# A change to a kernel

A Trainium2 kernel in raw Bass. Each change is traced through the code before it is run; then its result is given, and at the end why.

## The inputs

From the reference program:

~~~python
D_MODEL = 1024
BATCH = 1
SEQ = 256
DEPTH = 2
GRID_W = 64
CTX_LEN = 256
HEAD_DIM = 64
ROPE_THETA = 10000.0
NORM_EPS = 1e-6
NEG_INF = -1e30
A_HEADS = 4
A_KV_HEADS = 2
WINDOW = 128
A_BLOCK = 128
SSD_HEADS = 4
SSD_HEAD_DIM = 64
SSD_GROUPS = 2
SSD_STATE = 64
SSD_CHUNK = 128
SSD_CONV = 4
LRU_WIDTH = 256
LRU_BLOCKS = 4
LRU_BLOCK_DIM = LRU_WIDTH // LRU_BLOCKS
LRU_CONV = 4
LRU_C = 8.0
D_HEADS = 4
D_KV_HEADS = 2
Q_BLOCK = 128
N_EXPERTS = 64
N_EXPERT_GROUPS = 8
TOPK_GROUPS = 4
TOP_K = 8
EXPERT_HIDDEN = 256
SHARED_HIDDEN = 256
ROUTED_SCALE = 2.5
MOE_BLOCK = 128
A_Q = A_HEADS * HEAD_DIM
A_KV = A_KV_HEADS * HEAD_DIM
SSD_INNER = SSD_HEADS * SSD_HEAD_DIM
SSD_BC = SSD_GROUPS * SSD_STATE
SSD_CONV_CH = SSD_INNER + 2 * SSD_BC
D_Q = D_HEADS * HEAD_DIM
D_KV = D_KV_HEADS * HEAD_DIM
IN_SPLITS = (A_Q, A_KV, A_KV,
             SSD_INNER, SSD_INNER, SSD_BC, SSD_BC, SSD_HEADS, SSD_HEADS,
             LRU_WIDTH, LRU_WIDTH,
             D_Q, D_KV, D_KV)
~~~

The reference program's inputs, by name, type and shape:

~~~text
x: float32 [1, 256, 1024]
c: float32 [1, 1024]
ctx: float32 [1, 256, 1024]
c_ctx: float32 [1024]
w_ada: float32 [2, 1024, 6144]
b_ada: float32 [2, 6144]
g_mix_pre: float32 [2, 1024]
g_mix_post: float32 [2, 1024]
g_ffn_pre: float32 [2, 1024]
g_ffn_post: float32 [2, 1024]
w_in: float32 [2, 1024, 2312]
w_out: float32 [2, 1024, 1024]
a_sink: float32 [2, 4]
ssd_conv_w: float32 [2, 4, 512]
ssd_conv_b: float32 [2, 512]
ssd_dt_bias: float32 [2, 2, 4]
ssd_a_log: float32 [2, 2, 4]
ssd_d: float32 [2, 4]
ssd_norm: float32 [2, 256]
lru_conv_w: float32 [2, 4, 256]
lru_conv_b: float32 [2, 256]
lru_w_a: float32 [2, 2, 4, 64, 64]
lru_b_a: float32 [2, 2, 256]
lru_w_i: float32 [2, 2, 4, 64, 64]
lru_b_i: float32 [2, 2, 256]
lru_lambda: float32 [2, 2, 256]
d_q_norm: float32 [2, 64]
d_k_norm: float32 [2, 64]
router_w: float32 [2, 1024, 64]
router_bias: float32 [2, 64]
exp_w_gate: float32 [2, 64, 1024, 256]
exp_w_up: float32 [2, 64, 1024, 256]
exp_w_down: float32 [2, 64, 256, 1024]
sh_w_gate: float32 [2, 1024, 256]
sh_w_up: float32 [2, 1024, 256]
sh_w_down: float32 [2, 256, 1024]
~~~

## The kernel

This version passes the check below. Parts that the changes do not touch are left out, as marked.

~~~python
from contextlib import ExitStack
import concourse.bass as bass
from concourse import mybir
F32 = mybir.dt.float32
BF16 = mybir.dt.bfloat16
I32 = mybir.dt.int32
U32 = mybir.dt.uint32
ALU = mybir.AluOpType
ACT = mybir.ActivationFunctionType
AX = mybir.AxisListType.X
P = 128
DM = 1024
SEQ = 256
CTX = 256
T = CTX + SEQ
NT = T // P
# ... lines 17 to 19 left out
NE = 64
TOPK = 8
HID = 256
SLOTS = 64
# ... lines 24 to 28 left out
LRU_C = 8.0
C_A, C_Z, C_XBC, C_DT, C_LRU, C_D = 0, 512, 768, 1280, 1288, 1800
# ... lines 31 to 37 stand in the diff
for _n, _w in CONST:
    COFF[_n] = _o
    _o += _w
CKEEP = COFF["triS"]
def build(nc, I, out):
    ctx = ExitStack()
    with ctx:
        arena = ctx.enter_context(nc.sbuf_tensor("arena", [P, 53200], F32))
# ... lines 46 to 51 left out
        def at(off, *shape):
            n = 1
            for s in shape:
                n *= s
            v = arena[:, off:off + n]
            if len(shape) == 1:
                return v
            names = "abcd"[:len(shape)]
            return v.rearrange("p (" + " ".join(names) + ") -> p " + " ".join(names),
                               **{k: s for k, s in zip(names[1:], shape[1:])})
        def at16(off, *shape):
            n = 1
            for s in shape:
                n *= s
            v = arena[:, off:off + (n + 1) // 2].bitcast(BF16)
            if len(shape) == 1:
                return v
            names = "abcd"[:len(shape)]
            return v.rearrange("p (" + " ".join(names) + ") -> p " + " ".join(names),
                               **{k: s for k, s in zip(names[1:], shape[1:])})
# ... lines 72 to 76 left out
        rPROJ = region(9284)
        rXC = region(2048)
        rXT = region(1536)
        rC = region(CKEEP)
# ... lines 81 to 83 left out
        rMisc = region(300)
        X = at(rX, NT, DM)
        H = at(rH, NT, DM)
# ... lines 87 to 89 left out
        ring = [rRING + 6144 * k for k in range(3)]
# ... lines 91 to 117 left out
        PTB = [at(rPROJ + 5152 + 1536 + 512 * k, 512) for k in range(2)]
        JUNK = at(rXC, DM)
        OTMP = [at(rXC + 1024 + 512 * k, 512) for k in range(2)]
        IDENT = at(rC + COFF["ident"], P)
        TRIU = at(rC + COFF["triU"], P)
        TRIL = at(rC + COFF["triL"], P)
        IOTA = at(rC + COFF["iota"], P)
# ... lines 125 to 130 stand in the diff
        SSDN = at(o, 256); o += 256
        GQK = at(o, 6, HD); o += 384
        RW = at(o, 8, NE); o += 512
        RB = at(o, NE); o += 64
# ... lines 135 to 162 left out
        MX = at(o + 236, 3, 4)
        CT2 = CT
# ... lines 165 to 170 stand in the diff
        SEL = at(o, NT, NE); o += 256
        TOP = at(o, NT, NG, 8); o += 256
        MR = at(o, NT, NE); o += 256
        CI = at(o, NT, NE); o += 256
        GG = at(o, NT, NE); o += 256
        KV = at16(o, NT, NE, 3); o += 384
# ... lines 177 to 181 left out
        CNT = at(o, NE); o += 64
        NB = at(o, NE); o += 64
        PEND = at(o, NE); o += 64
        PST = at(o, NE); o += 64
        LE = at(o, NE); o += 64
# ... lines 187 to 213 stand in the diff
        SGT = at(rMOD + 1536, T)
        assert o <= rXT + 1536
        KV_DVE = 4
        DG = at(rHT, NT, TOPK - KV_DVE, P)
        YK = [at(rRING + 8192 * k, TOPK, DM) for k in range(2)]
# ... lines 219 to 225 stand in the diff
            s = ctx.enter_context(nc.semaphore(name))
            sems.append(s)
            return s
        sp_land = [sem(f"sp_land{k}") for k in range(3)]
# ... lines 230 to 246 left out
        pool_hr = sem("pool_hr")
        pool_g = [sem("pool_g0"), sem("pool_g1")]
        pool_s = [sem("pool_s0"), sem("pool_s1")]
        pool_go = sem("pool_go")
# ... lines 251 to 273 left out
        pe_rk = sem("pe_rk")
        pe_row = sem("pe_row")
# ... lines 276 to 282 stand in the diff
        pe_pv = sem("pe_pv")
        a_ss = sem("a_ss")
# ... lines 285 to 303 left out
        a_pt = sem("a_pt")
        a_so = sem("a_so")
# ... lines 306 to 312 stand in the diff
        a_fs = sem("a_fs")
        v_q = sem("v_q")
        v_ada = sem("v_ada")
        v_m64 = sem("v_m64")
# ... lines 317 to 322 stand in the diff
        v_u = sem("v_u")
        v_ld = sem("v_ld")
# ... lines 325 to 343 left out
        v_sel = sem("v_sel")
        v_eb = sem("v_eb")
# ... lines 346 to 351 stand in the diff
        v_yk = sem("v_yk")
        v_dg = sem("v_dg")
# ... lines 354 to 373 left out
        with nc.Block() as block:
            @block.sync
            def _(sp):
                for t in range(2):
                    sp.dma_start(X[:, t, :], I["ctx"][0, t * P:(t + 1) * P, :]).then_inc(sp_land[0], 16)
                    sp.dma_start(X[:, 2 + t, :], I["x"][0, t * P:(t + 1) * P, :]).then_inc(sp_land[0], 16)
                sp.dma_start(at(rC, CKEEP), I["consts"][:, 0:CKEEP]).then_inc(sp_land[1], 16)
                sp.dma_start(CRAW, I["consts"][:, CKEEP:CW].rearrange("p (a b) -> p a b", a=3)).then_inc(sp_land[1], 16)
                sp.dma_start(HC[:, 0, :], I["c_ctx"].rearrange("(p c) -> p c", c=8)).then_inc(sp_land[2], 16)
                sp.dma_start(HC[:, 1, :], I["c"][0].rearrange("(p c) -> p c", c=8)).then_inc(sp_land[2], 16)
                sp.wait_ge(sp_land[0], 64)
            @block.scalar
            def _(act):
                act.wait_ge(sp_land[2], 32)
                act.activation(SILC, HC.rearrange("p s c -> p c s"), ACT.Silu).then_inc(a_z, 1)
                act.wait_ge(a_z, 1)
            @block.vector
            def _(dve):
                dve.wait_ge(sp_land[1], 32)
                dve.tensor_copy(IDB, IDENT).then_inc(v_q, 1)
# ... lines 394 to 411 left out
        for l in range(DEPTH):
          last = l == DEPTH - 1
          TS = (2, 3) if last else (0, 1, 2, 3)
          NTS = len(TS)
          T0 = TS[0]
# ... lines 417 to 424 left out
          with nc.Block() as block:
            @block.sync
            def _(sp):
# ... lines 428 to 430 left out
                for n in range(N_STATIC):
# ... lines 432 to 434 left out
                    if n < P_PROJ:
                        sp.dma_start(at(ring[k], 8, 512), w_ada[:, :, n * 512:(n + 1) * 512]).then_inc(sp_land[k], 16)
                    elif n == P_PROJ:
                        sp.dma_start(at(ring[k], 8, 264)[:, :, 0:256], w_in[:, :, C_Z:C_Z + 256]).then_inc(sp_land[k], 16)
                        sp.dma_start(at(ring[k], 8, 264)[:, :, 256:264], w_in[:, :, C_DT:C_DT + 8]).then_inc(sp_land[k], 16)
                    elif n < P_ADA2:
                        c0 = (C_LRU, C_XBC, C_A, C_D)[n - P_PROJ - 1]
                        sp.dma_start(at(ring[k], 8, 512), w_in[:, :, c0:c0 + 512]).then_inc(sp_land[k], 16)
                    elif n < P_OUT:
                        w, c0 = ada2_width[n - P_ADA2], 2 * DM + 768 * (n - P_ADA2)
                        sp.dma_start(at(ring[k], 8, w), w_ada[:, :, c0:c0 + w]).then_inc(sp_land[k], 16)
                    elif n < P_SH:
                        sp.dma_start(at(ring[k], 8, 512), w_out[:, :, (n - P_OUT) * 512:(n - P_OUT + 1) * 512]).then_inc(sp_land[k], 16)
                    else:
                        w = at(ring[k], 2, 8, HID)
                        sp.dma_start(w[:, 0], lay("sh_w_gate", l).rearrange("(p c) n -> p c n", c=8)).then_inc(sp_land[k], 16)
                        sp.dma_start(w[:, 1], lay("sh_w_up", l).rearrange("(p c) n -> p c n", c=8)).then_inc(sp_land[k], 16)
                        sp.dma_start(at(ring[k] + 4096, 2, DM), lay("sh_w_down", l).rearrange("(c p) n -> p c n", c=2)).then_inc(sp_land[k], 16)
                eg = I["exp_w_gate"].rearrange("l e k n -> (l e) k n")
# ... lines 454 to 467 stand in the diff
                    sp.sem_inc(sp_go, 1)
                    sp.wait_ge(pe_gu, used + 1)
                    sp.sem_inc(sp_go, 1)
                    load_up(i * 3 + (3 + u), u)
                    sp.wait_ge(pe_dn, used + 1)
                    sp.sem_inc(sp_go, 1)
# ... lines 474 to 483 left out
                for k in range(3):
                    sp.wait_ge(sp_land[k], base_land[k] + 48 * ((NE - 1 - k) // 3 + 1))
                pairs = sp.value_load(NPR[0:1, 0:1], min_val=1, max_val=MAXB // 2 + 1)
                for u in range(2):
                    sp.wait_ge(pool_s[u], pairs * 16 + 16)
                sp.wait_ge(pe_dn, pairs * 2 + 1)
                sp.sem_inc(sp_go, 1)
                sp.wait_ge(pe_gu, pairs * 2 + 2)
# ... lines 492 to 497 left out
            def _(pool):
# ... lines 499 to 505 left out
                if last:
                    pool.memset(QKV["D"][:, 0:T0, 0:256], 0.0).then_inc(pool_dq, 1)
# ... lines 508 to 544 left out
                for j in range(4):
                    rows = RAD2[32 * j:32 * j + 2]
                    pool.dma_start(raw[j], rows[:, 0:960].rearrange("s (n w) -> s n w", n=5)).then_inc(pool_raw, 16)
                    pool.dma_start(raw_end[j], rows[:, 960:1024]).then_inc(pool_raw, 16)
# ... lines 549 to 555 left out
                pool.wait_ge(v_yn, NTS)
# ... lines 557 to 559 left out
                pool.wait_ge(v_x, NTS)
                pool.dma_start(MOD[:, 2, S0:], row_bcast(fin[3][S0:])).then_inc(pool_gate2, 16)
# ... lines 562 to 590 stand in the diff
                        pool.indirect_dma_start(out=yrows, out_offset=bass.IndirectOffsetOnAxis(ap=SIXS[u], axis=0),
# ... lines 592 to 599 stand in the diff
                pool.dma_reset(all_sems)
            @block.scalar
            def _(act):
                EPSC = COLS[:, 4:5]
                def out_of_transposes(base, tiles):
                    for j in range(2 * len(tiles)):
                        act.wait_ge(pe_tr, base + j + 1)
                        t, hh = tiles[j // 2], j % 2
                        act.activation(HT[:, 4 * hh:4 * hh + 4, tile_of(t)],
                                       bank[j % 2 if base else 6 + j % 2][:, :].rearrange("p (c n) -> p c n", c=4), ACT.Copy).then_inc(a_tr, 1)
                for t in range(NT):
                    act.activation(H[:, t, :], X[:, t, :], ACT.Square, accum_out=SS[:, t:t + 1]).then_inc(a_ss, 1)
                act.wait_ge(a_ss, 4)
                act.activation(SSTD, SS, ACT.Sqrt, bias=EPSC, scale=1.0 / DM).then_inc(a_ss, 1)
                r = 0
                for name, rows, pat in (("lru_conv_w", 8, "j (k p) -> (j k) p"), ("lru_conv_b", 2, "(k p) -> k p"),
# ... lines 616 to 619 left out
                    act.dma_start(PR[r:r + rows, :], lay(name, l).rearrange(pat, p=P)[0:rows]).then_inc(act_pr, 16)
# ... lines 621 to 629 left out
                for d in range(2):
                    for gi, name in enumerate(("lru_w_a", "lru_w_i")):
                        src = lay(name, l)[d].rearrange("(k two) i j -> two i k j", two=2)
                        for half in range(2):
                            dst = BD[64 * half:64 * half + 64, 4 * d + 2 * gi:4 * d + 2 * gi + 2, 64 * half:64 * half + 64]
                            act.dma_start(dst, src[half]).then_inc(act_par, 16)
                            n += 1
                for dst, src in ((DTB, lay("ssd_dt_bias", l).rearrange("d h -> (d h)")),
# ... lines 638 to 640 left out
                    act.dma_start(dst, row_bcast(src)).then_inc(act_par, 16)
# ... lines 642 to 734 left out
                for j in range(6):
                    act.wait_ge(pe_qk, j + 1)
                    q0 = 0 if j % 3 == 2 else K0
                    act.activation(QT["AD"[j // 3]][:, j % 3, q0:], bank[4 + j % 4][:, q0:], ACT.Copy).then_inc(a_qk, 1)
                for u in range(NU + 2):
# ... lines 740 to 750 left out
                    if u >= 2:
# ... lines 752 to 756 left out
                        act.activation(PTB[w % 2][:, 0:nk], bank[2 + w % 2][:, 0:nk], ACT.Copy).then_inc(a_pt, 1)
                for i, t in enumerate(TS):
# ... lines 759 to 764 left out
                    act.activation(SSTD[:, t:t + 1], SSO[:, t:t + 1], ACT.Sqrt, bias=EPSC, scale=1.0 / DM).then_inc(a_so, 1)
                    act.wait_ge(v_x, i + 1)
                    act.activation(H[:, t, :], X[:, t, :], ACT.Square, accum_out=SS[:, t:t + 1]).then_inc(a_ss, 1)
                    act.wait_ge(a_ss, 6 + 2 * i)
                    act.activation(SSTD[:, t:t + 1], SS[:, t:t + 1], ACT.Sqrt, bias=EPSC, scale=1.0 / DM).then_inc(a_ss, 1)
                out_of_transposes(8, TS)
                act.wait_ge(pe_rt, 1)
                act.activation(SGT[0:64, K0:], bank[0][0:64, K0:], ACT.Sigmoid).then_inc(a_rt, 1)
                for k in range(2):
                    act.wait_ge(pe_sh, 2 * k + 1)
# ... lines 775 to 804 stand in the diff
                for i, t in enumerate(TS):
# ... lines 806 to 808 left out
                    act.activation(H[:, 0, :], YS[:, t, :], ACT.Square, accum_out=SS[:, t:t + 1]).then_inc(a_fs, 1)
                act.wait_ge(a_fs, NTS)
                act.activation(SSTD[:, T0:], SS[:, T0:], ACT.Sqrt, bias=EPSC, scale=1.0 / DM).then_inc(a_fs, 1)
            @block.tensor
            def _(pe):
                def transposes(base, tiles):
                    for j in range(2 * len(tiles)):
                        t, hh = tiles[j // 2], j % 2
                        pe.wait_ge(v_h, base // 2 + j // 2 + 1)
                        if base + j >= 2:
                            pe.wait_ge(a_tr, base + j - 1)
                        for q in range(4):
                            c = 4 * hh + q
                            src = H[:, t, c:DM:8] if base else H[:, t, c * P:(c + 1) * P]
# ... lines 823 to 843 left out
                pe.transpose(bank[5][:, 0:66], PR[0:66, :], IDENT[0:66, 0:66]).then_inc(pe_pc, 1)
# ... lines 845 to 1015 left out
                def shared_down(j):
                    t, hf = TS[j // 2], j % 2
                    if j >= 2:
                        pe.wait_ge(a_sd, j - 1)
                    for k in range(2):
                        ins = pe.matmul(bank[2 + hf][:, :], SHT[:, k, tile_of(t)], wd[:, k, hf * 512:(hf + 1) * 512], start=(k == 0), stop=(k == 1))
                    ins.then_inc(pe_sd, 1)
# ... lines 1023 to 1041 left out
                pe.transpose(bank[0][0:1, 0:P], EB[:, 0:1], IDENT).then_inc(pe_row, 1)
                pe.sem_inc(pe_gu, 1)
                pe.sem_inc(pe_dn, 1)
                for j in range(NTS - 1, NTS + 1):
                    shared_down(j)
                pe.wait_ge(v_tab, 1)
# ... lines 1048 to 1074 stand in the diff
                    pe.wait_ge(sp_land[k], e * 16 + (base_land[k] + 48 - 16 * k))
                def down(b_par, k):
                    wv = at(ring[k] + 4096, 2, DM)
                    for c in range(2):
                        for cg in range(2):
                            ins = pe.matmul(bank[2 + b_par][64 * cg:64 * cg + 64, :], HIDT[b_par][:, c, :], wv[:, c, cg * 512:(cg + 1) * 512],
# ... lines 1081 to 1098 stand in the diff
                        up(0, k, range(8), True)
# ... lines 1100 to 1110 stand in the diff
                            pe.wait_ge(v_hid, b + 1)
                            up(1 - u, k, range(5, 6), False)
# ... lines 1113 to 1116 left out
                        with pe.Else():
                            with pe.If(slot == 1):
# ... lines 1119 to 1125 stand in the diff
                        pe.wait_ge(a_y, b + 1)
                        with pe.If(slot_now == 0):
# ... lines 1128 to 1134 left out
                pe.wait_ge(v_hid, pairs * 2 + 1)
                pe.sem_inc(pe_go, 1)
                pe.wait_ge(a_y, pairs * 2 + 2)
                pe.sem_inc(pe_go, 1)
# ... lines 1139 to 1148 left out
            def _(dve):
# ... lines 1150 to 1156 left out
                for t in range(NT):
                    dve.tensor_scalar(H[:, t, :], X[:, t, :], RSTD[:, t:t + 1], None, ALU.mult).then_inc(v_h, 1)
# ... lines 1159 to 1285 left out
                for i, t in enumerate(TS):
# ... lines 1287 to 1300 left out
                    ds = slice(dirs[0], dirs[-1] + 1)
# ... lines 1302 to 1365 left out
                for i, t in enumerate(TS):
# ... lines 1367 to 1371 left out
                    for hf in range(2):
# ... lines 1373 to 1375 left out
                        ins = dve.tensor_tensor(X[:, t, c], X[:, t, c], OTMP[hf], ALU.add)
                    ins.then_inc(v_x, 1)
                    dve.wait_ge(a_ss, 7 + 2 * i)
                    link(dve.reciprocal(RSTD[:, t:t + 1], SSTD[:, t:t + 1]))
                    dve.wait_ge(pool_mod2, 32)
# ... lines 1381 to 1386 stand in the diff
                dve.memset(BASE, 0.0).then_inc(v_pcl, 1)
                dve.memset(TAB, NE - 1).then_inc(v_pcl, 1)
                dve.wait_ge(v_pcl, 6)
                link(dve.tensor_scalar(KV[:, :, :, 0], KV[:, :, :, 0], COLS[:, 0:1], None, ALU.add))
                for t in range(NT):
                    link(dve.memset(KV[:, t, :, 1], float(P * t)))
                dve.wait_ge(pe_rtt, 1)
                sc, bi, sel, gr, ci, gg = (v[:, T0:] for v in (SC, BI, SEL, GR, CI, GG))
                dve.tensor_copy(sc, bank[1][:, 64 * T0:256].rearrange("p (t e) -> p t e", t=NTS)).then_inc(v_sc, 1)
# ... lines 1396 to 1419 left out
                dve.tensor_copy(SELB[:, T0:], sel).then_inc(v_sel, 1)
# ... lines 1421 to 1439 left out
                dve.tensor_scalar(EB[:, 0:1], EB[:, 1:2], float(NE - 1), None, ALU.min).then_inc(v_eb, 1)
# ... lines 1441 to 1445 left out
                link(dve.tensor_scalar(NBH[0:1, :], PEND[0:1, NE - 1:NE], 0.5, 0.25, ALU.mult, ALU.add))
                link(dve.tensor_copy(NPR, NBH[0:1, :]))
                dve.wait_ge(pe_row, 1)
                dve.tensor_copy(TAB[0:1, 0:P], bank[0][0:1, 0:P]).then_inc(v_tab, 1)
# ... lines 1450 to 1481 stand in the diff
                link(dve.tensor_scalar(wsum, wsum, ROUTED_SCALE, None, ALU.mult))
                link(dve.tensor_tensor(sc, sc, wsum.unsqueeze(2).broadcast_to([P, NTS, NE]), ALU.mult))
                for t in TS:
                    for k in range(TOPK):
                        link(dve.scalar_tensor_tensor(out=LE, in0=CI[:, t, :], scalar=float(k + 1), in1=SC[:, t, :],
                                                      op0=ALU.is_equal, op1=ALU.mult, accum_out=WK[:, t, k:k + 1]))
                for t in TS:
# ... lines 1489 to 1518 stand in the diff
                        dve.wait_ge(a_sd, 2 * NTS)
# ... lines 1520 to 1528 left out
                dve.wait_ge(a_fs, NTS + 1)
                link(dve.reciprocal(RSTD[:, T0:], SSTD[:, T0:]))
                dve.wait_ge(pool_gate2, 16)
                for t in TS:
                    link(dve.scalar_tensor_tensor(out=YS[:, t, :], in0=YS[:, t, :], scalar=RSTD[:, t:t + 1], in1=MOD[:, 2, t // 2, :],
                                                  op0=ALU.mult, op1=ALU.mult))
                    dve.tensor_tensor(X[:, t, :], X[:, t, :], YS[:, t, :], ALU.add).then_inc(v_end, 1)
                dve.wait_ge(v_end, NTS)
          nc.all_engine_barrier(sems_to_clear=all_sems)
        with nc.Block() as block:
            @block.sync
            def _(sp):
                for t in range(2):
                    sp.dma_start(out[0, t * P:(t + 1) * P, :], X[:, 2 + t, :]).then_inc(sp_land[0], 16)
                sp.wait_ge(sp_land[0], 32)
def host_constants():
    import numpy as np
    p = np.arange(P)[:, None]
    f = np.arange(P)[None, :]
    c = np.zeros((P, CW), np.float32)
    def put(name, v):
        c[:, COFF[name]:COFF[name] + v.shape[1]] = v
# ... lines 1551 to 1557 stand in the diff
    pos = np.arange(SEQ)
    inv = np.float32(10000.0) ** (-np.arange(0, HD // 2, 2, dtype=np.float32) / np.float32(HD // 2))
    ang = np.concatenate([(pos // 64).astype(np.float32)[:, None] * inv, (pos % 64).astype(np.float32)[:, None] * inv], axis=-1)
    for name, v in (("cos", np.cos(ang)), ("sin", np.sin(ang))):
        put(name, v.astype(np.float32).reshape(2, P, 32).transpose(1, 0, 2).reshape(P, 64))
    cols = np.zeros((P, 16), np.float32)
    pp = np.arange(P)
    cols[:, 0] = pp + 1
    cols[:, 1] = pp
# ... lines 1567 to 1572 stand in the diff
PARAMS = 16 * (8 + 6 + 6 + 1)
# ... lines 1574 to 1590 left out
~~~

## The check

Each version is built for the chip and then run in the instruction-level simulator with its race detector on. The run must end, and the outputs must be finite and agree with the reference within bounds. A version can fail by a data race, a semaphore race, a deadlock, NaN or inf, wrong values, a read of memory that it has not written, or a refusal by the build. The simulator fills memory that was never written with NaN and refuses most reads of bytes that still belong to an earlier tile. The race detector takes semaphore waits and drains, with what follows from them, as order. Queue order serves between TensorE's matmuls and transposes, except in the row-tile case below; on another engine it does not order a compute instruction's write after an earlier compute instruction's read, whatever the distance. It also counts as data races, when nothing orders them, two engines on one PSUM bank and 32-partition quadrant, reads included; two matmuls from different row tiles of one tiling mode into one bank and quadrant; and two Pool instructions in which different Q7 cores both read or both write the same 16 partitions, the cores being counted from each operand's start partition. A wait on an engine's compute instruction covers its earlier compute instructions. Most reads of SBUF or PSUM bytes last written under another tensor's name are refused, padding included.

## Change 1, to the kernel above

~~~diff
--- before.py
+++ after.py
@@ -31,7 +31,7 @@
 MAXB = (T * TOPK + NE * (SLOTS - 1)) // SLOTS
 TABN = 144
 CONST = [("ident", 128), ("triU", 128), ("triL", 128), ("iota", 128), ("cos", 64), ("sin", 64),
-         ("cols", 16), ("triS", 128), ("negL", 128), ("negU", 128)]
+         ("cols", 16), ("dup4", 128), ("dup2", 128), ("triS", 128), ("negL", 128), ("negU", 128)]
 CW = sum(w for _, w in CONST)
 COFF = {}
 _o = 0
@@ -125,6 +125,8 @@
         COS = at(rC + COFF["cos"], 2, 32)
         SIN = at(rC + COFF["sin"], 2, 32)
         COLS = at(rC + COFF["cols"], 16)
+        DUP4 = at(rC + COFF["dup4"], P)
+        DUP2 = at(rC + COFF["dup2"], P)
         CRAW = at(rH, 3, P)
         IDB, NEGL, NEGU, TRISB, ONESB = (at16(rB16 + 64 * k, P) for k in range(5))
         o = rPar
@@ -165,6 +167,7 @@
         HC = at(rMisc + 256, 2, 8)
         SILC = at(rMisc + 272, 8, 2)
         YS = at(rPROJ, NT, DM)
+        HP = at(rPROJ, NT, DM)
         o = rPROJ + 4096
         SC = at(o, NT, NE); o += 256
         BI = at(o, NT, NE); o += 256
@@ -187,27 +190,29 @@
         RROW = at(o, P); o += 128
         WSUM = at(o, NT); o += 4
         EB = at(o, 4); o += 4
-        OH = [at16(o + 256 * k, NT, P) for k in range(2)]; o += 512
+        OH = at16(o, NT, P); o += 256
         XG = [at(o + 512 * k, 512) for k in range(2)]; o += 1024
-        HS = at(o, 256); o += 256
+        HS = at(o, P); o += P
+        HIDB = at(o, P); o += P
         assert o <= rPROJ + 9284, o - rPROJ
-        HIDB = at(rMisc, 256)
         o = rXC
-        XGT = [at(o + 512 * k, 4, 2, SLOTS) for k in range(2)]; o += 1024
+        XGT = [at(o + 512 * k, 8, SLOTS) for k in range(2)]; o += 1024
         YSB = [at(o + 512 * k, 512) for k in range(2)]; o += 1024
         o = rXT
         HIDT = [at(o + 128 * k, 2, SLOTS) for k in range(2)]; o += 256
         SIXT = arena[:, o:o + TABN].bitcast(U32); o += TABN
         SIXS = [arena[:, o + k:o + k + 1].bitcast(U32) for k in range(2)]; o += 2
-        GIX = [arena[:, o + k:o + k + 1].bitcast(U32) for k in range(2)]; o += 2
+        GIX = arena[:, o:o + 4].bitcast(U32); o += 4
         TAB = arena[0:1, o:o + TABN].bitcast(I32); o += TABN
         TABP = arena[0:1, o:o + NE].bitcast(I32); o += NE
         NPR = arena[0:1, o:o + 1].bitcast(I32); o += 1
         NBH = at(o, 1); o += 1
-        RR = at(o, 4); o += 4
+        RR = at(o, NT, 2); o += 8
         BASE = at(o, 1); o += 1
         M3 = at(o, 4); o += 4
         TK = at(o, 4); o += 4
+        VX = at(o, 8); o += 8
+        KVP = at16(o, NT, 6); o += 12
         ONES64 = at(o, NE); o += 64
         SHT = at(rMOD, 2, T)
         SHS = at(rMOD + 1024, T)
@@ -219,7 +224,7 @@
         bank = [ctx.enter_context(nc.psum_tensor(f"bank{k}", [P, 512], F32)) for k in range(8)]
         mod_raw = nc.dram_tensor("mod_raw", (2, 4 * DM), F32, kind="Internal").ap()
         mod_fin = nc.dram_tensor("mod_fin", (64, P), F32, kind="Internal").ap()
-        hrows = nc.dram_tensor("hrows", (2 * (T + 1), 512), F32, kind="Internal").ap()
+        hrows = nc.dram_tensor("hrows", (4 * (T + 1), 256), F32, kind="Internal").ap()
         yrows = nc.dram_tensor("yrows", (2 * (TOPK * T + 1), 512), F32, kind="Internal").ap()
         sems = []
         def sem(name):
@@ -276,7 +281,7 @@
         pe_meta = sem("pe_meta")
         pe_gu = sem("pe_gu")
         pe_dn = sem("pe_dn")
-        pe_x = sem("pe_x")
+        pe_sp = sem("pe_sp")
         pe_h = sem("pe_h")
         pe_go = sem("pe_go")
         pe_yk = sem("pe_yk")
@@ -306,7 +311,6 @@
         a_rt = sem("a_rt")
         a_sh = sem("a_sh")
         a_sd = sem("a_sd")
-        a_xe = sem("a_xe")
         a_si = sem("a_si")
         a_h = sem("a_h")
         a_y = sem("a_y")
@@ -317,6 +321,7 @@
         v_pc = sem("v_pc")
         v_pcl = sem("v_pcl")
         v_h = sem("v_h")
+        v_hp = sem("v_hp")
         v_hm = sem("v_hm")
         v_v36 = sem("v_v36")
         v_c8 = sem("v_c8")
@@ -346,6 +351,8 @@
         v_tab = sem("v_tab")
         v_oh = sem("v_oh")
         v_ix = sem("v_ix")
+        v_vx = sem("v_vx")
+        v_xt = sem("v_xt")
         v_hid = sem("v_hid")
         v_six = sem("v_six")
         v_ml = sem("v_ml")
@@ -454,14 +461,13 @@
                 eu = I["exp_w_up"].rearrange("l e k n -> (l e) k n")
                 ed = I["exp_w_down"].rearrange("l e k n -> (l e) k n")
                 def load_up(e, k):
-                    w = at(ring[k], 2, 2, 4, HID)
+                    w = at(ring[k], 2, 8 * HID)
                     for j, src in enumerate((eg, eu)):
-                        sp.dma_start(w[:, j].rearrange("p h c n -> p h (c n)"),
-                                     src[bass.ds(l * NE + e, 1)].rearrange("a (h p c) n -> p (a h) (c n)", h=2, c=4)
+                        sp.dma_start(w[:, j], src[bass.ds(l * NE + e, 1)].rearrange("a (p c) n -> p (a c n)", c=8)
                                      ).then_inc(sp_land[k], 16)
                 def load_down(e, k):
-                    sp.dma_start(at(ring[k] + 4096, 2 * DM),
-                                 ed[bass.ds(l * NE + e, 1)].rearrange("a (p c) n -> p (a c n)", c=2)).then_inc(sp_land[k], 16)
+                    sp.dma_start(at(ring[k] + 4096, 2, DM),
+                                 ed[bass.ds(l * NE + e, 1)].rearrange("a (c p) n -> p (a c) n", c=2)).then_inc(sp_land[k], 16)
                 def reload(i, u):
                     used = sp.value_load(TABP[0:1, bass.ds(i * 3 + u, 1)], min_val=0, max_val=MAXB)
                     sp.wait_ge(sp_land[u], i * 48 + (base_land[u] + 48))
@@ -562,29 +568,33 @@
                 for k in range(2):
                     pool.memset(XG[k], 0.0).then_inc(pool_clr, 1)
                 pool.wait_ge(pool_clr, 9)
-                hdst = hrows[2:2 * (T + 1), :].rearrange("(t p h) n -> t p (h n)", t=NT, h=2)
+                hdst = hrows[4:4 * (T + 1), :].rearrange("(t p h) n -> t p (h n)", t=NT, h=4)
                 for i, t in enumerate(TS):
-                    pool.wait_ge(v_h, NT + i + 1)
-                    pool.dma_start(hdst[t], H[:, t, :]).then_inc(pool_hr, 16)
+                    pool.wait_ge(v_hp, i + 1)
+                    pool.dma_start(hdst[t], HP[:, t, :]).then_inc(pool_hr, 16)
                 pool.wait_ge(pool_hr, 16 * NTS)
                 for k in range(2):
-                    pool.dma_start(hrows[k:k + 1, :], X[0:1, 0, 0:512]).then_inc(pool_s[k], 16)
+                    pool.dma_start(hrows[2 * k:2 * k + 2, :].rearrange("(a h) n -> a (h n)", a=1), X[0:1, 0, 0:512]).then_inc(pool_s[k], 16)
                 def gather(k):
-                    pool.indirect_dma_start(out=XG[k], out_offset=None, in_=hrows,
-                                            in_offset=bass.IndirectOffsetOnAxis(ap=GIX[k], axis=0),
-                                            bounds_check=2 * (T + 1) - 1, oob_is_err=False).then_inc(pool_g[k], 16)
-                for b in range(3):
-                    pool.wait_ge(v_ix, b + 1)
-                    if b >= 2:
-                        pool.wait_ge(pe_x, b - 1)
-                    gather(b % 2)
+                    for h in range(2):
+                        pool.indirect_dma_start(out=XG[k][:, 256 * h:256 * h + 256], out_offset=None, in_=hrows,
+                                                in_offset=bass.IndirectOffsetOnAxis(ap=GIX[:, 2 * k + h:2 * k + h + 1], axis=0),
+                                                bounds_check=4 * (T + 1) - 1, oob_is_err=False).then_inc(pool_g[k], 16)
+                for j in range(2):
+                    pool.wait_ge(v_ix, j + 1)
+                    for k in range(2):
+                        if j:
+                            pool.wait_ge(v_xt, k + 1)
+                        gather(k)
                 pairs = pool.value_load(NPR[0:1, 0:1], min_val=1, max_val=MAXB // 2 + 1)
                 with pool.Fori(0, pairs) as i:
                     for u in range(2):
-                        pool.wait_ge(v_ix, i * 2 + (u + 4))
-                        pool.wait_ge(pe_x, i * 2 + (u + 2))
+                        if u == 0:
+                            pool.wait_ge(v_ix, i + 3)
+                            pool.sem_inc(pool_go, 1)
+                        pool.wait_ge(v_xt, i * 2 + (u + 3))
                         pool.sem_inc(pool_go, 1)
-                        gather((u + 1) % 2)
+                        gather(u)
                         pool.wait_ge(v_six, i * 2 + (u + 1))
                         pool.wait_ge(a_y, i * 2 + (u + 3))
                         pool.sem_inc(pool_go, 1)
@@ -592,8 +602,8 @@
                                                 in_=YSB[u], in_offset=None,
                                                 bounds_check=2 * (TOPK * T + 1) - 1, oob_is_err=False
                                                 ).then_inc(pool_s[u], 16)
-                pool.wait_ge(pool_g[0], pairs * 16 + 32)
-                pool.wait_ge(pool_g[1], pairs * 16 + 16)
+                for u in range(2):
+                    pool.wait_ge(pool_g[u], pairs * 32 + 64)
                 for u in range(2):
                     pool.wait_ge(pool_s[u], pairs * 16 + 16)
                 pool.sem_inc(pool_go, 1)
@@ -775,30 +785,25 @@
                     if k:
                         act.wait_ge(v_shm, k)
                     act.activation(SHS[:, K0:], bank[2 + 2 * k][:, K0:], ACT.Silu).then_inc(a_sh, 1)
+                act.wait_ge(pool_hr, 16 * NTS)
                 for j in range(2 * NTS):
                     act.wait_ge(pe_sd, j + 1)
                     act.activation(YS[:, TS[j // 2], (j % 2) * 512:(j % 2 + 1) * 512], bank[2 + j % 2][:, :], ACT.Copy).then_inc(a_sd, 1)
                 act.sem_inc(a_y, 2)
-                def xe(b_par, val):
-                    act.wait_ge(pe_x, val)
-                    act.activation(XGT[b_par], bank[(4, 6)[b_par]][:, :].rearrange("p (c h s) -> p c h s", c=4, h=2), ACT.Copy).then_inc(a_xe, 1)
                 def silu(b_par, val, free):
                     act.wait_ge(pe_gu, val + 1)
                     if free is not None:
                         act.wait_ge(v_hid, free)
-                    act.activation(HS[64:128, :], bank[b_par][0:64, 0:HID], ACT.Silu).then_inc(a_si, 1)
+                    act.activation(HS, bank[b_par][:, 0:P], ACT.Silu).then_inc(a_si, 1)
                 act.wait_ge(v_tab, 1)
                 pairs = act.value_load(NPR[0:1, 0:1], min_val=1, max_val=MAXB // 2 + 1)
-                xe(0, 1)
-                xe(1, 2)
                 silu(0, 1, None)
                 act.preload_act_table(ACT.Silu)
                 with act.Fori(0, pairs) as i:
                     for u in range(2):
                         act.wait_ge(pe_h, i * 2 + (u + 1))
-                        act.activation(HIDT[u], bank[5][:, 0:2 * SLOTS].rearrange("p (c s) -> p c s", c=2), ACT.Copy).then_inc(a_h, 1)
+                        act.activation(HIDT[u], bank[5][:, 0:P].rearrange("p (c s) -> p c s", c=2), ACT.Copy).then_inc(a_h, 1)
                         silu(1 - u, i * 2 + (u + 2), i * 2 + (u + 1))
-                        xe(u, i * 2 + (u + 3))
                         act.wait_ge(pe_dn, i * 2 + (u + 2))
                         act.wait_ge(pool_s[u], i * 16 + 16)
                         act.activation(YSB[u], bank[2 + u][:, :], ACT.Copy).then_inc(a_y, 1)
@@ -1048,27 +1053,25 @@
                 pairs = pe.value_load(NPR[0:1, 0:1], min_val=1, max_val=MAXB // 2 + 1)
                 def expert_of(b):
                     return pe.value_load(TAB[0:1, bass.ds(b, 1)], min_val=0, max_val=NE - 1)
-                def meta(b_par, b, val_oh, val_ix):
-                    e = expert_of(b)
+                def meta(val_oh, val_vx):
                     pe.wait_ge(v_oh, val_oh)
+                    if val_vx is not None:
+                        pe.wait_ge(v_vx, val_vx)
+                    for t in TS:
+                        ins = pe.matmul(bank[7][:, 0:6], OH[:, t, :], KVP[:, t, :], start=(t == T0), stop=(t == NT - 1))
+                    ins.then_inc(pe_meta, 1)
+                def spread(val_vx, val_ix):
+                    pe.wait_ge(v_vx, val_vx)
                     if val_ix is not None:
                         pe.wait_ge(v_ix, val_ix)
-                    for t in TS:
-                        ins = pe.matmul(bank[7][:, 0:3], OH[b_par][:, t, :], KV[:, t, bass.ds(e, 1), :].rearrange("p a c -> p (a c)"),
-                                        start=(t == T0), stop=(t == NT - 1))
-                    ins.then_inc(pe_meta, 1)
-                def turn_tokens(b_par, val):
-                    pe.wait_ge(pool_g[b_par], val)
-                    for c in range(4):
-                        ins = pe.transpose(bank[(4, 6)[b_par]][:, c * P:(c + 1) * P], XG[b_par][:, c:512:4], IDENT)
-                    ins.then_inc(pe_x, 1)
+                    pe.matmul(bank[7][:, 8:12], DUP4, VX[:, 0:4], start=True, stop=True)
+                    pe.matmul(bank[7][:, 12:14], DUP2, VX[:, 4:6], start=True, stop=True).then_inc(pe_sp, 1)
                 def up(b_par, k, chunks, last):
-                    wv = at(ring[k], 2, 2, 4, HID)
-                    for c8 in chunks:
-                        hh, c = c8 // 4, c8 % 4
-                        for gu in range(2):
-                            ins = pe.matmul(bank[b_par][64 * gu:64 * gu + 64, 0:HID], XGT[b_par][:, c, hh, :], wv[:, gu, hh, c, :],
-                                            start=(c8 == 0), stop=(c8 == 7))
+                    wv = at(ring[k], 2, 8, HID)
+                    for c in chunks:
+                        for nh in range(2):
+                            ins = pe.matmul(bank[b_par][64 * nh:64 * nh + 64, 0:HID].rearrange("p (g n) -> p g n", g=2), XGT[b_par][:, c, :],
+                                            wv[:, :, c, P * nh:P * nh + P], start=(c == 0), stop=(c == 7))
                     if last:
                         ins.then_inc(pe_gu, 1)
                 def expert_landed(e, k):
@@ -1081,18 +1084,15 @@
                                             start=(c == 0), stop=(c == 1))
                     ins.then_inc(pe_dn, 1)
                 def turn_hidden():
-                    for c in range(2):
-                        ins = pe.transpose(bank[5][:, c * SLOTS:(c + 1) * SLOTS], HIDB[64:128, c:HID:2], IDENT[64:128, 64:128])
-                    ins.then_inc(pe_h, 1)
-                meta(0, 0, 1, None)
-                meta(1, 1, 2, 1)
-                for j in range(NTS + 1, 2 * NTS):
-                    shared_down(j)
-                turn_tokens(0, 16)
-                meta(0, 2, 3, 2)
-                turn_tokens(1, 16)
+                    pe.transpose(bank[5][:, 0:P], HIDB, IDENT).then_inc(pe_h, 1)
+                for j in range(3):
+                    meta(j + 1, j if j else None)
+                    spread(j + 1, j if j else None)
+                    if j == 0:
+                        for q in range(NTS + 1, 2 * NTS):
+                            shared_down(q)
                 e = expert_of(0)
-                pe.wait_ge(a_xe, 1)
+                pe.wait_ge(v_xt, 1)
                 for k in range(3):
                     with pe.If(e % 3 == k):
                         expert_landed(e, k)
@@ -1100,11 +1100,14 @@
                 with pe.Fori(0, pairs) as i:
                     for u in range(2):
                         b = i * 2 + u
-                        meta(1 - u, b + 3, b + 4, b + 3)
+                        if u == 0:
+                            meta(i + 4, i + 3)
+                        else:
+                            spread(i + 4, i + 3)
                         slot_now = None if u == 0 else slot
                         e = expert_of(b + 1)
                         slot = pe.snap(e % 3)
-                        pe.wait_ge(a_xe, b + 2)
+                        pe.wait_ge(v_xt, b + 2)
                         def up_and_turn(k):
                             expert_landed(e, k)
                             up(1 - u, k, range(0, 5), False)
@@ -1119,7 +1122,6 @@
                                 up_and_turn(1)
                             with pe.Else():
                                 up_and_turn(2)
-                        turn_tokens(u, i * 16 + 32)
                         if u == 0:
                             slot_now = pe.snap(expert_of(b) % 3)
                         pe.wait_ge(a_h, b + 1)
@@ -1381,6 +1383,9 @@
                     link(dve.scalar_tensor_tensor(out=H[:, t, :], in0=X[:, t, :], scalar=RSTD[:, t:t + 1], in1=MOD[:, 0, t // 2, :],
                                                   op0=ALU.mult, op1=ALU.mult))
                     dve.tensor_tensor(H[:, t, :], H[:, t, :], MOD[:, 1, t // 2, :], ALU.add).then_inc(v_h, 1)
+                    dve.wait_ge(v_h, NT + i + 1)
+                    dve.tensor_copy(HP[:, t, :].rearrange("p (q c d) -> p q d c", q=4, c=8),
+                                    H[:, t, :].rearrange("p (q d c) -> p q d c", q=4, c=8)).then_inc(v_hp, 1)
                 dve.memset(GS12, 1.0e30).then_inc(v_pcl, 1)
                 dve.memset(ONES64, 1.0).then_inc(v_pcl, 1)
                 dve.memset(KV[:, :, :, 0], 0.0).then_inc(v_pcl, 1)
@@ -1450,32 +1455,75 @@
                 dve.wait_ge(v_tab, 1)
                 def expert_of(b):
                     return dve.value_load(TAB[0:1, bass.ds(b, 1)], min_val=0, max_val=NE - 1)
-                def one_hot(par, b, chain):
-                    e = expert_of(b)
-                    if not (isinstance(b, int) and b == 0):
-                        dve.wait_ge(v_oh, b)
-                    chain(dve.tensor_scalar(RR[:, T0:].unsqueeze(2), GG[:, T0:, bass.ds(e, 1)], BASE[:, 0:1], None, ALU.subtract))
-                    chain(dve.tensor_scalar(BASE, BASE, float(SLOTS), None, ALU.add))
-                    dve.tensor_tensor(OH[par][:, T0:], IOTA.unsqueeze(1).broadcast_to([P, NTS, P]),
-                                      RR[:, T0:].unsqueeze(2).broadcast_to([P, NTS, P]), ALU.is_equal).then_inc(v_oh, 1)
-                def rows(par, b, six, chain):
-                    if not (isinstance(b, int) and b == 0):
-                        dve.wait_ge(v_ix, b)
-                    chain(dve.tensor_copy(M3[:, 0:3], bank[7][:, 0:3]))
+                def one_hot(b, val, chain):
+                    es = [expert_of(b + k) for k in range(2)]
+                    if val is not None:
+                        dve.wait_ge(pe_meta, val)
+                    for k in range(2):
+                        chain(dve.tensor_scalar(RR[:, T0:, k:k + 1], GG[:, T0:, bass.ds(es[k], 1)], BASE[:, 0:1], None, ALU.subtract))
+                        chain(dve.tensor_copy(KVP[:, T0:, 3 * k:3 * k + 3], KV[:, T0:, bass.ds(es[k], 1), :].rearrange("p t a c -> p t (a c)")))
+                    chain(dve.tensor_scalar(BASE, BASE, float(P), None, ALU.add))
+                    return dve.tensor_tensor(OH[:, T0:].rearrange("p t (k s) -> p t k s", k=2),
+                                             IOTA.rearrange("p (k s) -> p k s", k=2).unsqueeze(1).broadcast_to([P, NTS, 2, SLOTS]),
+                                             RR[:, T0:].unsqueeze(3).broadcast_to([P, NTS, 2, SLOTS]), ALU.is_equal).then_inc(v_oh, 1)
+                def slots(val, val_sp, chain):
+                    dve.wait_ge(pe_meta, val)
+                    if val_sp is not None:
+                        dve.wait_ge(pe_sp, val_sp)
+                    for k in range(2):
+                        chain(dve.tensor_copy(M3[64 * k:64 * k + 64, 0:3], bank[7][64 * k:64 * k + 64, 3 * k:3 * k + 3]))
                     chain(dve.tensor_scalar(TK[:, 0:1], M3[:, 0:1], 0.0, BIG_ROW, ALU.is_equal, ALU.mult))
                     chain(dve.scalar_tensor_tensor(out=TK[:, 1:2], in0=M3[:, 0:1], scalar=M3[:, 1:2], in1=TK[:, 0:1], op0=ALU.add, op1=ALU.add))
-                    chain(dve.tensor_scalar(GIX[par], TK[:, 1:2], 2.0, COLS[:, 2:3], ALU.mult, ALU.add))
                     chain(dve.tensor_tensor(TK[:, 2:3], TK[:, 1:2], M3[:, 2:3], ALU.add))
-                    dve.tensor_scalar(six, TK[:, 2:3], 2.0, COLS[:, 2:3], ALU.mult, ALU.add).then_inc(v_ix, 1)
-                one_hot(0, 0, link)
-                one_hot(1, 1, link)
-                for b in range(3):
-                    dve.wait_ge(pe_meta, b + 1)
-                    if b == 2:
-                        dve.wait_ge(pool_g[0], 16)
-                    rows(b % 2, b, SIXT[:, b:b + 1], link)
-                    if b < 2:
-                        one_hot(b % 2, b + 2, link)
+                    chain(dve.tensor_scalar(VX[:, 0:4], COLS[:, 10:14], TK[:, 1:2], None, ALU.mult))
+                    dve.tensor_scalar(VX[:, 4:6], COLS[:, 14:16], TK[:, 2:3], None, ALU.mult).then_inc(v_vx, 1)
+                def indices(six, val, chain):
+                    dve.wait_ge(pe_sp, val)
+                    chain(dve.tensor_scalar(six, bank[7][:, 12:14], COLS[:, 2:3], None, ALU.add))
+                    dve.tensor_scalar(GIX, bank[7][:, 8:12], COLS[:, 5:6], None, ALU.add).then_inc(v_ix, 1)
+                def turn_tokens(k, val):
+                    dve.wait_ge(pool_g[k], val)
+                    dve.transpose(XGT[k].rearrange("p c (h s) -> p h c s", h=2),
+                                  XG[k].rearrange("p (h c d) -> p h c d", h=2, c=8)).then_inc(v_xt, 1)
+                one_hot(0, None, link)
+                slots(1, None, link)
+                one_hot(2, 1, link)
+                indices(SIXT[:, 0:2], 1, link)
+                slots(2, 1, link)
+                one_hot(4, 2, link)
+                for k in range(2):
+                    turn_tokens(k, 32)
+                indices(SIXT[:, 2:4], 2, link)
+                slots(3, 2, link)
+                one_hot(6, 3, link)
+                def product(par, val, hfree):
+                    dve.wait_ge(a_si, val)
+                    if hfree is not None:
+                        dve.wait_ge(pe_h, hfree)
+                    dve.tensor_tensor(HIDB, HS, bank[par][:, P:2 * P], ALU.mult).then_inc(v_hid, 1)
+                product(0, 1, None)
+                pairs = dve.value_load(NPR[0:1, 0:1], min_val=1, max_val=MAXB // 2 + 1)
+                PER = 12
+                with dve.Fori(0, pairs) as i:
+                    n = [0]
+                    def chain(ins):
+                        n[0] += 1
+                        ins.then_inc(v_ml, 1)
+                        dve.wait_ge(v_ml, i * PER + n[0])
+                    for u in range(2):
+                        b = i * 2 + u
+                        dve.wait_ge(pe_gu, b + 2)
+                        turn_tokens(u, i * 32 + 64)
+                        product(1 - u, b + 2, b + 1)
+                        if u == 0:
+                            dve.wait_ge(pool_g[1], i * 32 + 64)
+                            indices(SIXT[:, bass.ds(i * 2 + 4, 2)], i + 3, chain)
+                            slots(i + 4, i + 3, chain)
+                        else:
+                            one_hot(b + 7, i + 4, chain)
+                        dve.wait_ge(pool_s[u], i * 16 + 16)
+                        dve.tensor_copy(SIXS[u], SIXT[:, bass.ds(b, 1)]).then_inc(v_six, 1)
+                    assert n[0] == PER, n[0]
                 wsum = WSUM[:, T0:]
                 link(dve.tensor_reduce(wsum, sc, AX, ALU.add))
                 link(dve.reciprocal(wsum, wsum))
@@ -1489,30 +1537,6 @@
                     for k in range(KV_DVE, TOPK):
                         ins = dve.tensor_scalar(DG[:, t, k - KV_DVE, :], IDENT, WK[:, t, k:k + 1], None, ALU.mult)
                 ins.then_inc(v_dg, 1)
-                def product(par, val, hfree):
-                    dve.wait_ge(a_si, val)
-                    if hfree is not None:
-                        dve.wait_ge(pe_h, hfree)
-                    dve.tensor_tensor(HIDB[64:128, :], HS[64:128, :], bank[par][64:128, 0:HID], ALU.mult).then_inc(v_hid, 1)
-                product(0, 1, None)
-                pairs = dve.value_load(NPR[0:1, 0:1], min_val=1, max_val=MAXB // 2 + 1)
-                PER = 7
-                with dve.Fori(0, pairs) as i:
-                    for u in range(2):
-                        b = i * 2 + u
-                        n = [0]
-                        def chain(ins):
-                            n[0] += 1
-                            ins.then_inc(v_ml, 1)
-                            dve.wait_ge(v_ml, b * PER + n[0])
-                        dve.wait_ge(pe_meta, b + 4)
-                        dve.wait_ge(pool_g[1 - u], i * 16 + 16 * (1 + u))
-                        rows(1 - u, b + 3, SIXT[:, bass.ds(b + 3, 1)], chain)
-                        one_hot(u, b + 4, chain)
-                        product(1 - u, b + 2, b + 1)
-                        dve.wait_ge(pool_s[u], i * 16 + 16)
-                        dve.tensor_copy(SIXS[u], SIXT[:, bass.ds(b, 1)]).then_inc(v_six, 1)
-                        assert n[0] == PER, n[0]
                 for i, t in enumerate(TS):
                     dve.wait_ge(sp_yk[i % 2], 16 * (i // 2 + 1))
                     if i == 0:
@@ -1551,7 +1575,9 @@
     put("ident", (p == f).astype(np.float32))
     put("triU", (p <= f).astype(np.float32))
     put("triL", (p >= f).astype(np.float32))
-    put("iota", np.broadcast_to(f % SLOTS, (P, P)).astype(np.float32))
+    put("iota", np.broadcast_to(f, (P, P)).astype(np.float32))
+    put("dup4", (p % 32 == f % 32).astype(np.float32))
+    put("dup2", (p % 64 == f % 64).astype(np.float32))
     put("triS", (p < f).astype(np.float32))
     put("negL", np.where(p > f, np.float32(NEG), np.float32(0)))
     put("negU", np.where(f > p, np.float32(NEG), np.float32(0)))
@@ -1567,6 +1593,11 @@
     cols[:, 2] = pp >= 64
     cols[:, 3] = 1.0
     cols[:, 4] = EPS
+    cols[:, 5] = pp // 32
+    for k in range(4):
+        cols[:, 10 + k] = 4.0 * (pp // 32 == k)
+    for k in range(2):
+        cols[:, 14 + k] = 2.0 * (pp // 64 == k)
     cols[:, 9] = (pp % 32) // 8 == 2
     put("cols", cols)
     return c
~~~

### Trace

1. Diff walk, in order.
- CONST gains `dup4` and `dup2` before `triS`; CKEEP and region rC grow by 256 words. DUP4 and DUP2 are views.
- HP aliases YS at rPROJ. OH is one buffer for a pair of blocks; XG moves down; HS is [P,128]; HIDB leaves rMisc.
- XGT is [8,64]; GIX has 4 columns; RR, VX and KVP are new or wider. hrows is 4*(T+1) x 256.
- Semaphores: pe_x becomes pe_sp, a_xe goes, v_hp, v_vx and v_xt arrive.
- SP: load_up rows are (p c), load_down rows (c p).
- Pool: stores HP, makes two gathers per block, waits on v_xt.
- ACT: waits on pool_hr before YS; xe is removed; silu covers 128 partitions.
- PE: meta handles a pair, spread writes bank 7 columns 8:14, turn_tokens goes, turn_hidden is one transpose.
- DVE: HP copy, pairwise one_hot, slots, indices, 32x32 transposes; the weight work moves after the loop.
- Host: iota is f, dup4, dup2 and columns 5 and 10 to 15 are filled.

2. Space. In rPROJ the old tail was 512+1024+256 = 1792 words; the new one is 256+1024+128+128 = 1536, so its assert holds if it held before. In rXT: 256+144+2+4+144+64+1+1+8+1+4+4+8+12+64 = 717, below 1536. The arena total has left-out regions, so the effect of +256 words cannot be formed.

3. Do the gathered values reach the right places? HP holds at q*256+c*32+d the value H[q*256+d*8+c]. DUP4 with VX gives out[m, col] = 4*TK[32*col + m%32], and GIX adds m//32. Thus partition 32q+s' of XG[k], half h, holds quarter q of slot 32h+s'. The 32x32 transpose puts H[(32q+d)*8+c] on partition 32q+d, column c, slot 32h+s'. That is row p*8+c, which load_up's `(p c)` also gives. DVE transposes by 32x32 blocks in the Trainium skill's VectorE page, so this movement suits it.

4. Hidden layer. `up` puts hidden half nh on partitions 64nh, gate in columns 0:128 and up in 128:256. HS and HIDB follow, with one PSUM input in the product. The transpose gives bank 5 [j, 64nh+s], viewed as (c s); HIDT row j of c is hidden c*128+j, and load_down's `(c p)` agrees.

5. Indices at the ends. MAXB = (4096+4032)//64 = 127, so pairs is at most 64. The last one_hot(b+7) has b=127 and reads TAB 134 and 135, under 144. SIXT's last slice starts at 63*2+4=130. BASE steps 128 per pair while iota spans 64..127 for k=1, so the comparison equals the old one at BASE+64. Uses of IOTA in left-out lines are not judged.

6. Chain count: indices 1, slots 2+4 = 6, one_hot 2*2+1 = 5; total 12 = PER, with n shared by both u.

7. Gather hand-offs. Prologue gathers pairs 0 and 1; turn_tokens waits 32, then i*32+64. Pool ends with pairs*32+64 = 64 prologue plus 32 per trip, exact. Is GIX rewritten under a gather? The prologue's second indices follows both 32 waits; in the loop `dve.wait_ge(pool_g[1], i * 32 + 64)` and the turn at u=0 close it. XGT[u] is rewritten after pe_gu b+2, and block b's `up` gives exactly b+2 counting the initial sem_inc.

8. HP against YS: `act.wait_ge(pool_hr, 16 * NTS)` orders the Pool DMA reads before ACT's writes. What rPROJ held while HP is written is in left-out lines.

9. Bank 7. Writers on PE: meta (0:6) and spread (8:14). Readers on DVE: slots (0:6) and indices (8:14). All touch all four quadrants. Are writes kept from reads in the other columns as well? DVE prologue order: one_hot gives v_oh 1; slots 1 gives v_vx 1; one_hot(2,1) gives v_oh 2; indices(…,1) waits pe_sp 1 and reads bank 7, giving v_ix 1; slots(2,1) gives v_vx 2. PE order: meta 1, spread 1, shared_down, then `meta(2, 1)`, whose waits are v_oh 2 and v_vx 1.

10. Meta 2 against indices 1. v_oh 2 and v_vx 1 are both incremented before indices 1 on DVE, so they do not cover its reads. In the other direction indices 1 waits only for pe_sp 1, from spread 1, which precedes meta 2. The v_ix 1 wait sits in spread 2, after meta 2 in the queue. Could shared_down between them order it? It waits on a_sd from ACT; ACT's waits there are pe_sd and pool_hr, and pool_hr depends on v_hp, not on v_ix. So meta 2 writes bank 7 and `dve.tensor_scalar(six, bank[7][:, 12:14], …)` reads it unordered. The columns are disjoint, but the skill's PSUM page says two engines collide per bank and quadrant, whatever the address.

11. Meta 3: waits v_oh 3 and v_vx 2. v_vx 2 covers indices 1, yet indices 2 follows v_oh 3 and waits only pe_sp 2, so the pair meta 3 / indices 2 is open too. Spread 1 waits v_vx 1, and spread 2 waits v_vx 2 and v_ix 1; these close.

12. Does the loop repeat it? meta(i+4) comes at u=0. DVE's indices(i+3) follow product(1, 2i+2), which waits a_si 2i+2; that silu waited pe_gu 2i+3, given by an `up` queued after meta i+4. A wait covers earlier PE work, so the loop is ordered. Slots and spread are tied by pe_meta, pe_sp, v_vx and v_ix. The exposure is the prologue only, in both layers.

13. Stops elsewhere? Prologue waits form no cycle: Pool needs v_ix 1, then v_xt; DVE's turns need only pair 0's gathers; PE's meta 3 needs v_oh 3, issued before the turns. The wsum work moved after the loop feeds only WK and DG; their consumers are in left-out lines.

14. Weighing. The arithmetic and counts agree. The certain gap is bank 7 between meta 2 (then meta 3) on PE and indices 1 (then 2) on DVE, with no semaphore path either way. A detector working on order rather than timing should report a PSUM bank race in layer 0's expert prologue. Region growth and the earlier contents of rPROJ remain smaller, unseen risks.

Verdict before the run: it fails with a data race (chance of passing: 12 in 100).

### Result

The version failed with a data race.

~~~text
PsumBankConflict: PSUM bank conflict (core 0): PE WRITE(bank7) and the earlier DVE READ(bank7) both use PSUM bank 7, partitions 0-31, and nothing orders them: the earlier instruction is DVE instruction #525 and engine PE is only synchronized with DVE instructions through #523.
Prior Instruction I-3976 : DVE TensorScalarPtr wait:S[v_q]>=242 out=[dt.uint32@arena_set+48598:[[53200, 128], [1, 4]]] in=[dt.float32@bank7_set+8:[[512, 128], [1, 4]], dt.float32@arena_set+50377:[[53200, 128], [1, 1]]] op0=AluOpType.add reverse0=False op1=AluOpType.bypass reverse1=False apply_transpose=False is_tensor_scalar_addr=False is_scalar_tensor_tensor=False is_tensor_tensor_scan=False negate_second_output=False  update:S[v_ix]++1
Current Instruction I-2481 :  PE Matmult wait:S[v_vx]>=1 out=[dt.float32@bank7_set:[[512, 128], [1, 6]]] in=[dt.bfloat16@arena_set+97674:[[106400, 128], [1, 6]], dt.bfloat16@arena_set+87760:[[106400, 128], [1, 128]]] start_tensor_calc=True stop_tensor_calc=False tile_size=(128, 128) tile_position=(0, 0) 
~~~

## Trying a fix

Steps 10 and 11 found it: the read is `indices(SIXT[:, 0:2], 1, link)` (`bank7_set+8`, `v_ix`), and the write is meta 2, which waits for `v_vx` 1. Meta 3 has the same gap against indices 2; both need `v_ix` before writing bank 7.

~~~diff
--- before.py
+++ after.py
@@ -1087,4 +1087,6 @@
                     pe.transpose(bank[5][:, 0:P], HIDB, IDENT).then_inc(pe_h, 1)
                 for j in range(3):
+                    if j:
+                        pe.wait_ge(v_ix, j)
                     meta(j + 1, j if j else None)
                     spread(j + 1, j if j else None)
~~~

Meta 2 and meta 3 now follow the last bank 7 read of indices 1 and 2. No cycle arises: those reads need spreads 1 and 2, queued earlier on PE, and the turns between need only pair 0's gathers. Counts and space stay unchanged. The loop is already ordered through `pe_gu` and `a_si`. The DVE transposes, later banks and left-out users remain the risk, since the first fault stopped the run before them. Chance of passing: 70 in 100.

The patched version passed the check.

The pass confirms the added waits: no fault showed behind the bank 7 race. It cures the fault in the simulator; the patched version was not run on a chip. The wait for `v_ix` 2 was not tested alone. Given up is meta 3's freedom to run before pair 0's gathers and turns are done. Issuing `indices` before `one_hot` in the DVE prologue, so that `v_oh` covers its reads, is another place to mend, not tried here; the waits for pair 0's gathers must then still come before the second `indices`, which rewrites GIX.

## Why change 1 failed

The rule that decides the case comes from the check: two engines on one PSUM bank and quadrant need an order, reads included and whatever the columns. In the earlier kernel `meta` itself waited on v_ix, which DVE raised only after `rows` had read the bank.

On a chip an overlap raises PSUM_COLLISION and can corrupt the read, by the Trainium skill's PSUM page; whether the two overlap in time is not run.

The trace in hindsight. Step 10 decided it and holds. It quotes the `six` read of 12:14; the message names the following `GIX` read of 8:12, in the same function and under the same missing wait. Recounts agree: 717 words in rXT, MAXB 127, 12 chained operations, and a count of 64 on each gather semaphore from the gathers before the loop. Step 11's second gap, meta 3 against the second `indices`, was not reached by the failing run; in the patched version the wait for v_ix 2 closes it. The pass bears out step 12's order in the loop. It also settles the doubts about the contents of rPROJ and the growth of rC, for the simulator. Steps 2, 5, 8 and 13 leave parts to lines not printed.

To carry over. When a second producer's results are put into unused columns of a PSUM bank, check each access by one engine against every access to that bank and quadrant by another, reads included, in the prologue as well as the loop, since disjoint columns do not separate two engines.
